# A change to a kernel

A Trainium2 kernel in Tile. Each change is traced through the code before it is run; then its result is given, and at the end why.

## The inputs

From the reference program:

~~~python
D_MODEL = 1024
BATCH = 1
SEQ = 256
DEPTH = 2
HEAD_DIM = 64
N_Q_HEADS = 16
N_KV_HEADS = 4
GROUP = N_Q_HEADS // N_KV_HEADS
WINDOW = 128
BLOCK = 128
ROT_DIM = HEAD_DIM // 4
ROPE_THETA = 500000.0
Q_WIDTH = N_Q_HEADS * HEAD_DIM
KV_WIDTH = N_KV_HEADS * HEAD_DIM
D_RNN = 1024
RNN_BLOCKS = 16
RNN_BW = D_RNN // RNN_BLOCKS
CONV_WIDTH = 4
LRU_C = 8.0
POOL_WINDOWS = (2, 4, 8, 16)
N_POOL_GROUPS = len(POOL_WINDOWS)
D_POOL = 1024
POOL_GW = D_POOL // N_POOL_GROUPS
N_BRANCHES = 3
D_FF = 4 * D_MODEL
EPS = 1e-6
NEG_INF = -1e30
D_IN = Q_WIDTH + 2 * KV_WIDTH + 2 * D_RNN + D_POOL + N_BRANCHES * D_MODEL
SPLITS = tuple(np.cumsum([Q_WIDTH, KV_WIDTH, KV_WIDTH, D_RNN, D_RNN, D_POOL]).tolist())
kernel_name = "hybrid_swa_rglru_pool_gated_block"
_drawn_inputs = setup_inputs
def setup_inputs(seed: int = 0) -> dict:
    key = jax.random.key(seed)
    ks = jax.random.split(key, 24)
    f32 = jnp.float32
    def nrm(k, shape, fan_in):
        return jax.random.normal(k, shape, f32) * (fan_in ** -0.5)
    def gain(k, shape):
        return 1.0 + 0.05 * jax.random.normal(k, shape, f32)
    L = DEPTH
    a0 = jax.random.uniform(ks[11], (L, D_RNN), f32, 0.9, 0.999)
    return {
        "x": jax.random.normal(ks[0], (BATCH, SEQ, D_MODEL), f32),
        "norm_mix_pre": gain(ks[1], (L, D_MODEL)),
        "norm_mix_post": gain(ks[2], (L, D_MODEL)),
        "w_in": nrm(ks[3], (L, D_MODEL, D_IN), D_MODEL),
        "attn_sinks": 0.5 * jax.random.normal(ks[4], (L, N_Q_HEADS), f32),
        "w_attn_br": nrm(ks[5], (L, Q_WIDTH, D_MODEL), Q_WIDTH),
        "conv_w": nrm(ks[6], (L, CONV_WIDTH, D_RNN), CONV_WIDTH),
        "conv_b": 0.01 * jax.random.normal(ks[7], (L, D_RNN), f32),
        "w_rg_a": nrm(ks[8], (L, RNN_BLOCKS, RNN_BW, RNN_BW), RNN_BW),
        "b_rg_a": 0.01 * jax.random.normal(ks[9], (L, D_RNN), f32),
        "w_rg_i": nrm(ks[10], (L, RNN_BLOCKS, RNN_BW, RNN_BW), RNN_BW),
        "b_rg_i": 0.01 * jax.random.normal(ks[12], (L, D_RNN), f32),
        "lru_lambda": jnp.log(a0) - jnp.log1p(-a0),
        "w_rnn_br": nrm(ks[13], (L, D_RNN, D_MODEL), D_RNN),
        "w_pool_groups": nrm(ks[14], (L, N_POOL_GROUPS, POOL_GW, POOL_GW), POOL_GW),
        "pool_scale": gain(ks[15], (L, D_POOL)),
        "w_pool_br": nrm(ks[16], (L, D_POOL, D_MODEL), D_POOL),
        "w_out": nrm(ks[17], (L, D_MODEL, D_MODEL), D_MODEL),
        "norm_mlp_pre": gain(ks[18], (L, D_MODEL)),
        "norm_mlp_post": gain(ks[19], (L, D_MODEL)),
        "w_mlp_up": nrm(ks[20], (L, D_MODEL, D_FF), D_MODEL),
        "w_mlp_down": nrm(ks[21], (L, D_FF, D_MODEL), D_FF),
    }
def setup_inputs(seed=0):
    import zlib
    import numpy as np
    out = dict(_drawn_inputs(seed))
    spreads = {}
    factors = {'attn_sinks': 4.217, 'conv_b': 4.258, 'b_rg_a': 62.322, 'b_rg_i': 39.283}
    for name, (base, spread) in spreads.items():
        noise = np.random.default_rng([zlib.crc32(name.encode()), seed]).standard_normal(out[name].shape)
        drawn = base * np.exp(spread * noise) if base else spread * noise
        out[name] = __import__('jax').numpy.asarray(drawn.astype(out[name].dtype))
    for name, factor in factors.items():
        out[name] = (out[name] * factor).astype(out[name].dtype)
    return out
~~~

## The kernel

This version passes the check below. Parts that the changes do not touch are left out, as marked.

~~~python
from contextlib import ExitStack
import numpy as np
import concourse.bacc as bacc
import concourse.bass as bass
import concourse.tile as tile
from concourse import mybir
from concourse.bass_utils import run_bass_kernel_spmd
F32 = mybir.dt.float32
F32R = mybir.dt.float32r
AF = mybir.ActivationFunctionType
ALU = mybir.AluOpType
PSUM = bass.MemoryType.PSUM
L = 2
D = 1024
T = 256
P = 128
NC_ = 8
EPS = 1e-6
WINDOWS = (2, 4, 8, 16)
HU_COLS = 1024
SQRT_2_PI = 0.7978845608028654
PG_PRE, PG_MLP, PCONVW, PCONVB, PBA, PBI, PLAM, PSCALE, PSINK = 0, 8, 16, 48, 56, 64, 72, 80, 88
NPAR = 104
def trunk(ctx, tc, x, wts, rgw, par, gpost, ctab, out):
    nc = tc.nc
    V, A, PE = nc.vector, nc.scalar, nc.tensor
    const = ctx.enter_context(tc.tile_pool(name="const", bufs=1))
    raws = ctx.enter_context(tc.tile_pool(name="raws", bufs=4))
    his = ctx.enter_context(tc.tile_pool(name="his", bufs=6))
    los = ctx.enter_context(tc.tile_pool(name="los", bufs=6))
    acts = ctx.enter_context(tc.tile_pool(name="acts", bufs=3))
    tmp = ctx.enter_context(tc.tile_pool(name="tmp", bufs=28))
    gpool = ctx.enter_context(tc.tile_pool(name="gpool", bufs=1))
    small = ctx.enter_context(tc.tile_pool(name="small", bufs=24))
    pa = ctx.enter_context(tc.tile_pool(name="pa", bufs=4, space=PSUM))
    pb = ctx.enter_context(tc.tile_pool(name="pb", bufs=4, space=PSUM))
    def ttile(shape, dt=F32, nm="t"):
        return tmp.tile(shape, dt, tag="t", name=nm)
    def stile(n, nm="s"):
        return small.tile([P, 16], F32, tag="s", name=nm)[:, 0:n]
    def bank(shape, nm="ps"):
        return pb.tile(shape, F32, tag="b", name=nm)
    def abank(shape, nm="pa"):
        return pa.tile(shape, F32, tag="a", name=nm)
    def split(hi, lo, src, scale=None):
        if scale is None:
            A.activation(hi, src, AF.Copy)
            V.tensor_tensor(out=lo, in0=src, in1=hi.bitcast(F32), op=ALU.subtract)
        else:
            A.activation(hi, src, AF.Copy, scale=scale)
            V.scalar_tensor_tensor(out=lo, in0=src, scalar=scale, in1=hi.bitcast(F32),
                                   op0=ALU.mult, op1=ALU.subtract)
    def mm3(o, lh, ll, rh, rl, start, stop, **kw):
        PE.matmul(o, lh, rh, start=start, stop=False, **kw)
# ... lines 55 to 73 stand in the diff
    def load_to(n):
        while st["load"] < min(n, NHU):
            i = st["load"]
            r = raws.tile([P, HU_COLS], F32, tag="raw", name=f"raw{i}")
            nc.sync.dma_start(r[:], wts[i])
            raw_t[i] = r
            st["load"] += 1
    def split_to(n):
        while st["split"] < min(n, NHU):
            i = st["split"]
            load_to(i + 1)
            r = raw_t.pop(i)
            wh = his.tile([P, HU_COLS], F32R, tag="wh", name=f"wh{i}")
            wl = los.tile([P, HU_COLS], F32R, tag="wl", name=f"wl{i}")
            split(wh[:], wl[:], r[:])
            hu_t[i] = (wh, wl)
            st["split"] += 1
        load_to(n + 3)
    def take(n):
        split_to(st["use"] + n)
        r = [hu_t.pop(st["use"] + i) for i in range(n)]
        st["use"] += n
# ... lines 96 to 101 stand in the diff
    def channel_consts():
        V.tensor_scalar(hb[:], prm[:, :, PBA:PBA + 16], 0.5, None, op0=ALU.mult)
        lam = prm[:, :, PLAM:PLAM + 8]
        c1 = stile(16).rearrange("p (l c) -> p l c", l=L)
        e = stile(16).rearrange("p (l c) -> p l c", l=L)
        s = stile(16).rearrange("p (l c) -> p l c", l=L)
        z = stile(16).rearrange("p (l c) -> p l c", l=L)
        q = stile(16).rearrange("p (l c) -> p l c", l=L)
        mx = stile(16).rearrange("p (l c) -> p l c", l=L)
        V.tensor_scalar(c1, lam, -1.0, None, op0=ALU.mult)
        V.tensor_scalar(mx, c1, 0.0, None, op0=ALU.max)
        V.tensor_tensor(out=c1, in0=c1, in1=lam, op=ALU.min)
        A.activation(e, c1, AF.Exp)
        V.tensor_scalar(s, e, 2.0, None, op0=ALU.add)
        V.reciprocal(z, s)
        V.tensor_tensor(out=s, in0=e, in1=z, op=ALU.mult)
        V.tensor_tensor(out=z, in0=s, in1=s, op=ALU.mult)
        V.tensor_scalar(q, z, 1.0 / 17, 1.0 / 15, op0=ALU.mult, op1=ALU.add)
        for n in (13, 11, 9, 7, 5, 3, 1):
            V.tensor_tensor(out=q, in0=q, in1=z, op=ALU.mult)
            V.tensor_scalar(q, q, 1.0 / n, None, op0=ALU.add)
        V.tensor_tensor(out=q, in0=q, in1=s, op=ALU.mult)
        V.scalar_tensor_tensor(out=q, in0=q, scalar=2.0, in1=mx, op0=ALU.mult, op1=ALU.add)
        V.tensor_scalar(kk[:], q, 2.0, None, op0=ALU.mult)
        V.tensor_scalar(nk2[:], q, -4.0, None, op0=ALU.mult)
    def to_features(tt, gain, hi, lo):
        for half in range(2):
            ps = bank([P, 4, P])
            for j in range(4):
                c = half * 4 + j
                PE.transpose(ps[:, j, :], h[:, tt, c * P:(c + 1) * P], ident)
            for j in range(4):
                c = half * 4 + j
                split(hi[:, c, tt * P:(tt + 1) * P], lo[:, c, tt * P:(tt + 1) * P], ps[:, j, :],
                      scale=gain[:, c:c + 1])
    def sumsq(srcs, scale=1.0):
        ss = stile(2)
        for i, s in enumerate(srcs):
            junk = ttile([P, 512], nm="junk")
            A.activation(junk[:], s, AF.Square, scale=scale, accum_out=ss[:, i:i + 1])
        tot = stile(1)
        V.tensor_tensor(out=tot, in0=ss[:, 0:1], in1=ss[:, 1:2], op=ALU.add)
        return tot
    def rsqrt(tot):
        sd = stile(1)
        r = stile(1)
        A.activation(sd, tot, AF.Sqrt, scale=1.0 / D, bias=eps)
        V.reciprocal(r, sd)
        return r
    def halves(tt):
        return [h[:, tt, 0:512], h[:, tt, 512:1024]]
    def add_normed(tt, banks, rs, gB):
        for nh in range(2):
            sl = slice(nh * 512, (nh + 1) * 512)
            t = ttile([P, 512], nm="pn")
            V.scalar_tensor_tensor(out=t[:], in0=banks[nh][:], scalar=rs, in1=gB[:, sl],
                                   op0=ALU.mult, op1=ALU.mult)
            V.tensor_tensor(out=h[:, tt, sl], in0=h[:, tt, sl], in1=t[:], op=ALU.add)
    def new_pair(nm):
        return (acts.tile([P, NC_, T], F32R, tag="hi", name=nm + "h"),
                acts.tile([P, NC_, T], F32R, tag="lo", name=nm + "l"))
    def w_unit(hus, xh, xl):
        ps = bank([P, 2, T])
        for n in range(2):
            for i, (wh, wl) in enumerate(hus):
                a = wh.rearrange("p (k n) -> p k n", k=4)
                b = wl.rearrange("p (k n) -> p k n", k=4)
                for k in range(4):
                    c = 4 * i + k
                    mm3(ps[:, n, :], a[:, k, n * P:(n + 1) * P], b[:, k, n * P:(n + 1) * P],
                        xh[:, c, :], xl[:, c, :], c == 0, c == 7)
        return ps
    def s_hu(ps, hu, xh, xl, c0, tt, start, stop):
        wh, wl = hu
        a = wh.rearrange("p (k n) -> p k n", k=2)
        b = wl.rearrange("p (k n) -> p k n", k=2)
        for k in range(2):
            tsl = slice(tt * P, (tt + 1) * P)
            mm3(ps, xh[:, c0 + k, tsl], xl[:, c0 + k, tsl], a[:, k, :], b[:, k, :],
                start and k == 0, stop and k == 1)
    uh = ul = None
    rstd = [None, None]
    def pre_mix(tt, l):
# ... lines 185 to 205 stand in the diff
            t2 = ttile([P, nh, 16], nm="rt2")
            V.tensor_tensor(out=t1[:], in0=x16, in1=cos_t[tt][:, 0:nh, :], op=ALU.mult)
            V.tensor_tensor(out=t2[:, :, 0:8], in0=t3[:, :, 8:16], in1=sin_t[tt][:, 0:nh, 0:8], op=ALU.mult)
            V.tensor_tensor(out=t2[:, :, 8:16], in0=t3[:, :, 0:8], in1=sin_t[tt][:, 0:nh, 8:16], op=ALU.mult)
            V.tensor_tensor(out=x16, in0=t1[:], in1=t2[:], op=ALU.add)
        def qkv_chunk(ch):
            hus = take(4)
            toks = []
            for tt in range(2):
# ... lines 215 to 220 stand in the diff
                t = ttile([P, 512], nm="qkv")
                A.activation(t[:], ps[:], AF.Copy, scale=rstd[tt] if ch == 0 else r8[tt])
# ... lines 223 to 228 stand in the diff
            ps = bank([P, 2, T])
            for j in range(2):
                for tt in range(2):
                    PE.transpose(ps[:, j, tt * P:(tt + 1) * P], toks[tt][:, (c0 + j) * P:(c0 + j + 1) * P], ident)
            t = ttile([P, 2, T], nm="qkT")
            A.activation(t[:], ps[:], AF.Copy)
            return t
        def bcast_rstd():
            ps = bank([P, T])
            for tt in range(2):
                dg = ttile([P, P], nm="dg")
                V.tensor_scalar(dg[:], ident, rstd[tt], None, op0=ALU.mult)
                PE.matmul(ps[:, tt * P:(tt + 1) * P], ones, dg[:], start=True, stop=True)
# ... lines 242 to 248 stand in the diff
                m = stile(8)
                snk = prm[:, l, PSINK + 8 * a:PSINK + 8 * a + 8]
                w = T if blk else P
                mk = mask if blk else mask[:, P:T]
                hp = 2 if blk else 4
                nb = 8 // hp
                sc = [abank([P, hp, w]) for _ in range(nb)]
                for j in range(4):
                    for b in range(2):
# ... lines 258 to 264 stand in the diff
                        hd = i * hp + j
                        V.tensor_tensor_reduce(out=ps[:, j, :], in0=ps[:, j, :], in1=mk, scale=1.0,
                                               scalar=snk[:, hd:hd + 1], op0=ALU.add, op1=ALU.max,
                                               accum_out=m[:, hd:hd + 1])
                negm = stile(8)
                V.tensor_scalar(negm, m, -1.0, None, op0=ALU.mult)
                es = stile(8)
                V.tensor_tensor(out=es, in0=snk, in1=m, op=ALU.subtract)
                sums = stile(8)
                pt = []
                for i in range(nb):
                    pr = ttile([P, hp, w], nm="pr")
                    for j in range(hp):
                        hd = i * hp + j
                        A.activation(pr[:, j, :], sc[i][:, j, :], AF.Exp, bias=negm[:, hd:hd + 1],
                                     accum_out=sums[:, hd:hd + 1])
                    pt.append(pr)
                A.activation(es, es, AF.Exp)
                V.tensor_tensor(out=sums, in0=sums, in1=es, op=ALU.add)
                rden = stile(8)
                V.reciprocal(rden, sums)
                for i in range(nb):
                    for j in range(hp):
                        hd = i * hp + j
                        V.tensor_scalar(pt[i][:, j, :], pt[i][:, j, :], rden[:, hd:hd + 1], None, op0=ALU.mult)
                g8["p"] = lambda hd: pt[hd // hp][:, hd % hp, :]
            def transp():
                for kt in range(2 if blk else 1):
                    for b in range(2):
                        ps = bank([P, 4, P])
                        for g in range(4):
                            PE.transpose(ps[:, g, :], g8["p"](4 * b + g)[:, kt * P:(kt + 1) * P], ident)
                        t = ttile([P, 4, P], nm="pT")
                        A.activation(t[:], ps[:], AF.Copy)
                        g8[b, kt] = t
            def pv():
                ps = bank([P, 4, P])
                nk = 2 if blk else 1
                for b in range(2):
                    for kt in range(nk):
                        kv = 2 * a + b
                        PE.matmul(ps[b * 64:b * 64 + 64, :, :], vt[kt][:, 256 + kv * 64:256 + kv * 64 + 64],
                                  g8[b, kt][:], start=(kt == 0), stop=(kt == nk - 1))
# ... lines 308 to 332 stand in the diff
            s = xp
            sh = 1
            lo_ix = 0
            while sh < w:
                lo_ix += sh
                s2 = ttile([P, 2, 272], nm="sw")
                V.tensor_tensor(out=s2[:, :, lo_ix:272], in0=s[:, :, lo_ix:272], in1=s[:, :, lo_ix - sh:272 - sh],
                                op=ALU.add)
                s = s2
                sh *= 2
            pd = ttile([P, 2, T], nm="pd")
            V.scalar_tensor_tensor(out=pd[:], in0=s[:, :, 16:272], scalar=1.0 / w, in1=xp[:, :, 16:272],
                                   op0=ALU.mult, op1=ALU.subtract)
            fx = ttile([P, 2, 16], nm="fx")
            V.tensor_tensor(out=fx[:, :, 0:w], in0=s[:, :, 16:16 + w],
                            in1=rcnt[:, 0:w].unsqueeze(1).to_broadcast([P, 2, w]), op=ALU.mult)
            V.tensor_tensor(out=pd[:, :, 0:w], in0=fx[:, :, 0:w], in1=xp[:, :, 16:16 + w], op=ALU.subtract)
            ph = ttile([P, 2, T], F32R, nm="ph")
            pl = ttile([P, 2, T], F32R, nm="pl")
# ... lines 352 to 399 stand in the diff
            A.activation(y2[:], y[:], AF.Square)
            V.tensor_scalar(y2[:], y2[:], 0.044715, 1.0, op0=ALU.mult, op1=ALU.add)
            V.tensor_tensor(out=y2[:], in0=y2[:], in1=y[:], op=ALU.mult)
            A.activation(y2[:], y2[:], AF.Tanh, scale=SQRT_2_PI)
            V.scalar_tensor_tensor(out=y[:], in0=y2[:], scalar=1.0, in1=y[:], op0=ALU.add, op1=ALU.mult)
            gel.append(y)
            ahead()
        rnh, rnl = new_pair("rn")
        tails = []
        def rnn_tail(j, t, av, v):
            A.activation(t[:], t[:], AF.Sqrt, scale=0.25)
            V.tensor_tensor(out=v[:], in0=v[:], in1=t[:], op=ALU.mult)
            for n in range(2):
# ... lines 413 to 436 stand in the diff
            for gi, dst in ((0, tr), (1, ti)):
                pg = bank([P, 2, T])
                for n in range(2):
                    PE.matmul(pg[:, n, :], rg[:, gi, n, :], xc[:, n, :], start=True, stop=True)
                for n in range(2):
                    c = 2 * j + n
                    A.activation(dst[:, n, :], pg[:, n, :], AF.Tanh, scale=0.5,
                                 bias=hb[:, l, 8 * gi + c:8 * gi + c + 1])
            V.tensor_scalar(tr[:], tr[:], 1.0, 0.0, op0=ALU.add, op1=ALU.max)
            for n in range(2):
                c = 2 * j + n
                A.activation(av[:, n, :], tr[:, n, :], AF.Exp, scale=nk2[:, l, c:c + 1])
                A.activation(tr[:, n, :], tr[:, n, :], AF.Tanh, scale=kk[:, l, c:c + 1])
            V.scalar_tensor_tensor(out=ti[:], in0=ti[:], scalar=1.0, in1=xc[:], op0=ALU.add, op1=ALU.mult)
            V.scalar_tensor_tensor(out=ti[:], in0=av[:], scalar=1.0, in1=ti[:], op0=ALU.add, op1=ALU.mult)
            tails.append((j, tr, av, ti))
# ... lines 453 to 460 stand in the diff
        gB = gpool.tile([P, D], F32, tag="g", name="gB")
        nc.sync.dma_start(gB[:], gpost[l, 0])
        mix = [[abank([P, 512]) for _ in range(2)] for _ in range(2)]
        for i in range(4):
            hu, = take(1)
            for tt in range(2):
                s_hu(mix[tt][0][:], hu, mh, ml, 2 * i, tt, i == 0, i == 3)
            ahead()
# ... lines 469 to 486 stand in the diff
        yb = [[abank([P, 512]) for _ in range(2)] for _ in range(2)]
        def new_hidden():
            return (acts.tile([P, 2, 4, T], F32R, tag="hi", name="hid"))
# ... lines 490 to 495 stand in the diff
                    for i in range(2):
                        a = hus[2 * u + i][0].rearrange("p (k n) -> p k n", k=4)
                        b = hus[2 * u + i][1].rearrange("p (k n) -> p k n", k=4)
                        for k in range(4):
                            c = 4 * i + k
# ... lines 501 to 519 stand in the diff
                split(hid[:, 0, 2 * u:2 * u + 2, :], hid[:, 1, 2 * u:2 * u + 2, :], z[:])
                ahead()
            return hid
        def down(fc, hid):
            for nh in range(2):
                for i in range(2):
                    hu, = take(1)
                    for tt in range(2):
                        s_hu(yb[tt][nh][:], hu, hid[:, 0], hid[:, 1], 2 * i, tt, fc == 0 and i == 0, False)
                    ahead()
        hid = up_first()
        for fc in range(1, 8):
            nxt = up(fc)
            down(fc - 1, hid)
            hid = nxt
# ... lines 535 to 551 stand in the diff
    return w.reshape(2, 4, P, n, 256).transpose(3, 0, 2, 1, 4).reshape(2 * n, P, HU_COLS)
def _s_units(w):
    kh, n = w.shape[0] // 256, w.shape[1] // 512
    return w.reshape(kh, 2, P, n, 512).transpose(3, 0, 2, 1, 4).reshape(n, kh, P, HU_COLS)
def _cols(v):
# ... lines 557 to 563 stand in the diff
    c[:, 256:512] = np.where((k <= q + P) & (k > q), 0.0, -1e30)
    c[:, 512:528] = (1.0 / np.arange(1, 17)).astype(np.float32)
    inv = np.float32(500000.0) ** (-np.arange(0, 16, 2, dtype=np.float32) / np.float32(16))
    ang = np.arange(T, dtype=np.float32)[:, None] * inv[None, :].astype(np.float32)
    cos, sin = np.cos(ang), np.sin(ang)
    for i in range(2):
# ... lines 570 to 576 stand in the diff
    units, rg, par, gp = [], [], [], []
    for l in range(L):
        w = i["w_in"][l]
        o = np.cumsum([0, 1024, 256, 256, 1024, 1024, 1024, 1024, 1024, 1024])
        q, kv, xr, yr, pp = w[:, :1024][:, qc], w[:, 1024:1536], w[:, o[3]:o[4]], w[:, o[4]:o[5]], w[:, o[5]:o[6]]
        ga, gr, gpl = w[:, o[6]:o[7]], w[:, o[7]:o[8]], w[:, o[8]:o[9]]
        units.append(_s_units(kv)[0])
# ... lines 584 to 594 stand in the diff
        gated(gr, i["w_rnn_br"][l])
        for u in _s_units(i["w_out"][l]):
            units.append(u)
        up = _w_units(i["w_mlp_up"][l]).reshape(8, 4, P, HU_COLS)
        dn = _s_units(i["w_mlp_down"][l]).reshape(2, 8, 2, P, HU_COLS).transpose(1, 0, 2, 3, 4).reshape(8, 4, P, HU_COLS)
        units.append(up[0])
        for f in range(1, 8):
            units.append(up[f])
            units.append(dn[f - 1])
        units.append(dn[7])
        blk = np.zeros((4, P, 2, 2, P), np.float32)
        for gi, nm in enumerate(("w_rg_a", "w_rg_i")):
            for b in range(16):
                c, s = b // 2, (b % 2) * 64
                blk[c // 2, s:s + 64, gi, c % 2, s:s + 64] = i[nm][l][b]
        rg.append(blk)
        par.append(np.concatenate(
            [_cols(i["norm_mix_pre"][l]), _cols(i["norm_mlp_pre"][l])]
            + [_cols(i["conv_w"][l][t]) for t in range(4)]
            + [_cols(i[n][l]) for n in ("conv_b", "b_rg_a", "b_rg_i", "lru_lambda", "pool_scale")]
            + [np.broadcast_to(i["attn_sinks"][l], (P, 16))], axis=1))
        gp.append([np.broadcast_to(i[n][l], (P, D)) for n in ("norm_mix_post", "norm_mlp_post")])
    f = np.ascontiguousarray
    return {
        "x": f(i["x"].reshape(T, D)),
        "wts": f(np.concatenate(units, 0)),
        "rgw": f(np.stack(rg)),
        "par": f(np.stack(par, 1)),
        "gpost": f(np.array(gp)),
        "ctab": _constants(),
    }
def kernel(**inputs):
    arrays = _layout({k: np.asarray(v) for k, v in inputs.items()})
    nc = bacc.Bacc("TRN2", target_bir_lowering=False, num_devices=1)
    args = [nc.dram_tensor(n, a.shape, mybir.dt.from_np(a.dtype), kind="ExternalInput").ap()
            for n, a in arrays.items()]
    out = nc.dram_tensor("out", (T, D), F32, kind="ExternalOutput").ap()
# ... lines 632 to 634 left out
    return r.results[0]["out"].reshape(1, T, D)
~~~

## The check

Each version is built for the chip and then run in the instruction-level simulator with its race detector on. The run must end, and the outputs must be finite and agree with the reference within bounds. A version can fail by a data race, a semaphore race, a deadlock, NaN or inf, wrong values, a read of memory that it has not written, or a refusal by the build. The simulator fills memory that was never written with NaN and refuses most reads of bytes that still belong to an earlier tile. Tile gives a tile its slot at its first write; tiles of one tag take their slots in the order in which the code first writes them, while other ready work may be reordered; a deadlock over slots is found when the kernel is built.

## Change 1, to the kernel above

~~~diff
--- before.py
+++ after.py
@@ -55,19 +55,22 @@
         PE.matmul(o, lh, rl, start=False, stop=False, **kw)
         PE.matmul(o, ll, rh, start=False, stop=stop, **kw)
     h = const.tile([P, 2, D], F32, name="h")
-    for tt in range(2):
-        nc.sync.dma_start(h[:, tt, :], x[tt * P:(tt + 1) * P, :])
+    idt = const.tile([P, P], F32, name="idt")
     cst = const.tile([P, ctab.shape[1]], F32, name="cst")
     prm = const.tile([P, L, NPAR], F32, name="prm")
-    ident = cst[:, 0:128]
+    nc.sync.dma_start(h[:, 0, 0:512], x[0:P, 0:512])
+    nc.scalar.dma_start(idt[:], ctab[:, 0:P])
+    nc.sync.dma_start(h[:, 0, 512:1024], x[0:P, 512:1024])
+    nc.scalar.dma_start(prm[:], par)
+    ident = idt[:]
     ones = cst[:, 128:256]
     mask = cst[:, 256:512]
     rcnt = cst[:, 512:528]
     cos_t = [cst[:, 528 + 128 * i:528 + 128 * (i + 1)].rearrange("p (h d) -> p h d", d=16) for i in range(2)]
     sin_t = [cst[:, 784 + 128 * i:784 + 128 * (i + 1)].rearrange("p (h d) -> p h d", d=16) for i in range(2)]
-    eps = cst[:, 1040:1041]
-    nc.sync.dma_start(cst[:], ctab)
-    nc.sync.dma_start(prm[:], par)
+    ept = const.tile([P, 1], F32, name="ept")
+    V.memset(ept[:], EPS)
+    eps = ept[:]
     NHU = wts.shape[0]
     st = {"load": 0, "split": 0, "use": 0}
     raw_t, hu_t = {}, {}
@@ -96,6 +99,19 @@
         return r
     def ahead():
         split_to(st["use"] + 2)
+    clock = {"n": 0}
+    due = []
+    def later(d, fn):
+        due.append((clock["n"] + d, fn))
+    def tick():
+        clock["n"] += 1
+        run = [f for n, f in due if n <= clock["n"]]
+        due[:] = [(n, f) for n, f in due if n > clock["n"]]
+        for f in run:
+            f()
+    def flush():
+        while due:
+            tick()
     hb = const.tile([P, L, 16], F32, name="hb")
     kk = const.tile([P, L, 8], F32, name="kk")
     nk2 = const.tile([P, L, 8], F32, name="nk2")
@@ -185,21 +201,18 @@
         to_features(tt, prm[:, l, PG_PRE:PG_PRE + 8], uh, ul)
         rstd[tt] = rsqrt(sumsq(halves(tt)))
     uh, ul = new_pair("u")
+    load_to(1)
+    pre_mix(0, 0)
+    load_to(2)
+    nc.sync.dma_start(h[:, 1, :], x[P:T, :])
     split_to(2)
-    for tt in range(2):
-        pre_mix(tt, 0)
-    channel_consts()
+    nc.scalar.dma_start(cst[:], ctab)
+    pending = [lambda: pre_mix(1, 0)]
     for l in range(L):
-        side = []
-        def step(n=1):
-            for _ in range(n):
-                if side:
-                    side.pop(0)()
         qT = {}
         vt = []
-        kT = None
+        kTs, rBs = [], []
         r8 = [None, None]
-        rB = None
         def rope(t3, tt, nh):
             x16 = t3[:, :, 0:16]
             t1 = ttile([P, nh, 16], nm="rt1")
@@ -215,6 +228,10 @@
                 ps = bank([P, 512])
                 for i in range(4):
                     s_hu(ps[:], hus[i], uh, ul, 2 * i, tt, i == 0, i == 3)
+                    if i == 2 and tt == 0:
+                        for f in pending:
+                            f()
+                        pending.clear()
                 if ch > 0 and r8[tt] is None:
                     r8[tt] = stile(1)
                     V.tensor_scalar(r8[tt], rstd[tt], 0.125, None, op0=ALU.mult)
@@ -223,6 +240,7 @@
                 n = 4 if ch == 0 else 8
                 rope(t[:, 0:n * 64].rearrange("p (h d) -> p h d", d=64), tt, n)
                 toks.append(t)
+                tick()
             ahead()
             return toks
         def transpose_qk(toks, c0):
@@ -242,7 +260,6 @@
             t = ttile([P, T], nm="rB")
             A.activation(t[:], ps[:], AF.Copy)
             return t
-        ath = atl = None
         def attn_group(a, blk):
             g8 = {}
             def scores():
@@ -258,7 +275,7 @@
                         hd = 4 * b + j
                         rows = slice(b * 64, b * 64 + 64)
                         PE.matmul(sc[hd // hp][:, hd % hp, :], qT[a, j // 2][rows, j % 2, blk * P:(blk + 1) * P],
-                                  kT[rows, a, 0:w], start=True, stop=True)
+                                  kTs[0][rows, a, 0:w], start=True, stop=True)
                 for i in range(nb):
                     ps = sc[i]
                     for j in range(hp):
@@ -308,25 +325,31 @@
                 sl = slice(blk * P, (blk + 1) * P)
                 split(ath[:, 4 * a:4 * a + 4, sl], atl[:, 4 * a:4 * a + 4, sl], ps[:])
             return [scores, transp, pv]
-        toks = qkv_chunk(0)
-        vt = toks
-        kT = transpose_qk(toks, 0)
-        rB = bcast_rstd()
+        vt = qkv_chunk(0)
+        if l == 0:
+            channel_consts()
+        def after_kv():
+            kTs.append(transpose_qk(vt, 0))
+            rBs.append(bcast_rstd())
+        later(1, after_kv)
         ath, atl = new_pair("at")
+        def q_transposes(a, toks):
+            for gp in range(2):
+                qT[a, gp] = transpose_qk(toks, 2 * gp)
         for a in range(2):
             toks = qkv_chunk(1 + a)
-            for gp in range(2):
-                qT[a, gp] = transpose_qk(toks, 2 * gp)
-            for blk in range(2):
-                side += attn_group(a, blk)
-            if a == 0:
-                step(1)
+            later(1, lambda a=a, toks=toks: q_transposes(a, toks))
+        for gi in range(4):
+            sc_, tr_, pv_ = attn_group(gi // 2, gi % 2)
+            later(3 + 4 * gi, sc_)
+            later(5 + 4 * gi, tr_)
+            later(7 + 4 * gi, pv_)
         def rBb():
-            return rB.unsqueeze(1).to_broadcast([P, 2, T])
+            return rBs[0].unsqueeze(1).to_broadcast([P, 2, T])
         pooled = []
         for j, w in enumerate(WINDOWS):
             ps = w_unit(take(2), uh, ul)
-            step()
+            tick()
             xp = ttile([P, 2, 272], nm="xp")
             nc.gpsimd.memset(xp[:, :, 0:16], 0.0)
             V.tensor_tensor(out=xp[:, :, 16:272], in0=ps[:], in1=rBb(), op=ALU.mult)
@@ -352,48 +375,58 @@
             split(ph[:], pl[:], pd[:])
             pooled.append((ph, pl))
             ahead()
+        merged = []
+        def gate():
+            ps = w_unit(take(2), uh, ul)
+            tick()
+            th = ttile([P, 2, T], nm="th")
+            V.tensor_tensor(out=th[:], in0=ps[:], in1=rBb(), op=ALU.mult)
+            A.activation(th[:], th[:], AF.Tanh, scale=0.5)
+            ahead()
+            return th
+        def project(j, th, xh, xl, last):
+            ps2 = w_unit(take(2), xh, xl)
+            tick()
+            if len(merged) < 4:
+                mg = ttile([P, 2, T], nm="mg")
+                V.scalar_tensor_tensor(out=mg[:], in0=th[:], scalar=1.0, in1=ps2[:], op0=ALU.add, op1=ALU.mult)
+                merged.append(mg)
+            else:
+                V.scalar_tensor_tensor(out=th[:], in0=th[:], scalar=1.0, in1=ps2[:], op0=ALU.add, op1=ALU.mult)
+                V.tensor_tensor(out=merged[j][:], in0=merged[j][:], in1=th[:], op=ALU.add)
+            if last:
+                split(mh[:, 2 * j:2 * j + 2, :], ml[:, 2 * j:2 * j + 2, :], merged[j][:], scale=0.5)
+            ahead()
+        def branch(xh, xl, last=False, first=None):
+            ths = [gate()]
+            if first:
+                first()
+            for j in range(4):
+                if j < 3:
+                    ths.append(gate())
+                project(j, ths[j], xh, xl, last)
         pmh, pml = new_pair("pm")
-        for i in range(2):
-            (wh, wl), = take(1)
-            a4 = wh.rearrange("p (g k n) -> p g k n", g=2, k=2)
-            b4 = wl.rearrange("p (g k n) -> p g k n", g=2, k=2)
-            for gg in range(2):
-                g = 2 * i + gg
-                ps = bank([P, 2, T])
-                for n in range(2):
-                    for k in range(2):
-                        mm3(ps[:, n, :], a4[:, gg, k, n * P:(n + 1) * P], b4[:, gg, k, n * P:(n + 1) * P],
-                            pooled[g][0][:, k, :], pooled[g][1][:, k, :], k == 0, k == 1)
-                for n in range(2):
-                    c = 2 * g + n
-                    split(pmh[:, c, :], pml[:, c, :], ps[:, n, :], scale=prm[:, l, PSCALE + c:PSCALE + c + 1])
-            ahead()
-        merged = []
-        def branch(xh, xl, last=False):
-            for j in range(4):
-                ps = w_unit(take(2), uh, ul)
-                step()
-                th = ttile([P, 2, T], nm="th")
-                V.tensor_tensor(out=th[:], in0=ps[:], in1=rBb(), op=ALU.mult)
-                A.activation(th[:], th[:], AF.Tanh, scale=0.5)
+        def pool_groups():
+            for i in range(2):
+                (wh, wl), = take(1)
+                a4 = wh.rearrange("p (g k n) -> p g k n", g=2, k=2)
+                b4 = wl.rearrange("p (g k n) -> p g k n", g=2, k=2)
+                for gg in range(2):
+                    g = 2 * i + gg
+                    ps = bank([P, 2, T])
+                    for n in range(2):
+                        for k in range(2):
+                            mm3(ps[:, n, :], a4[:, gg, k, n * P:(n + 1) * P], b4[:, gg, k, n * P:(n + 1) * P],
+                                pooled[g][0][:, k, :], pooled[g][1][:, k, :], k == 0, k == 1)
+                    for n in range(2):
+                        c = 2 * g + n
+                        split(pmh[:, c, :], pml[:, c, :], ps[:, n, :], scale=prm[:, l, PSCALE + c:PSCALE + c + 1])
                 ahead()
-                ps2 = w_unit(take(2), xh, xl)
-                step()
-                if len(merged) < 4:
-                    mg = ttile([P, 2, T], nm="mg")
-                    V.scalar_tensor_tensor(out=mg[:], in0=th[:], scalar=1.0, in1=ps2[:], op0=ALU.add, op1=ALU.mult)
-                    merged.append(mg)
-                else:
-                    V.scalar_tensor_tensor(out=th[:], in0=th[:], scalar=1.0, in1=ps2[:], op0=ALU.add, op1=ALU.mult)
-                    V.tensor_tensor(out=merged[j][:], in0=merged[j][:], in1=th[:], op=ALU.add)
-                if last:
-                    split(mh[:, 2 * j:2 * j + 2, :], ml[:, 2 * j:2 * j + 2, :], merged[j][:], scale=0.5)
-                ahead()
-        branch(pmh, pml)
+        branch(pmh, pml, first=pool_groups)
         gel = []
         for j in range(4):
             ps = w_unit(take(2), uh, ul)
-            step()
+            tick()
             y = ttile([P, 2, T], nm="yr")
             V.tensor_tensor(out=y[:], in0=ps[:], in1=rBb(), op=ALU.mult)
             y2 = ttile([P, 2, T], nm="y2")
@@ -413,24 +446,7 @@
                 V.tensor_tensor_scan(v[:, n, :], av[:, n, :], v[:, n, :], 0.0, ALU.mult, ALU.add)
             V.tensor_tensor(out=v[:], in0=v[:], in1=gel[j][:], op=ALU.mult)
             split(rnh[:, 2 * j:2 * j + 2, :], rnl[:, 2 * j:2 * j + 2, :], v[:], scale=0.5)
-        for j in range(4):
-            rg = ttile([P, 2, 2, P], nm="rg")
-            nc.sync.dma_start(rg[:], rgw[l, j])
-            ps = w_unit(take(2), uh, ul)
-            step()
-            xp = ttile([P, 2, 272], nm="xr")
-            nc.gpsimd.memset(xp[:, :, 0:3], 0.0)
-            V.tensor_tensor(out=xp[:, :, 3:259], in0=ps[:], in1=rBb(), op=ALU.mult)
-            xc = ttile([P, 2, T], nm="xc")
-            for n in range(2):
-                c = 2 * j + n
-                A.activation(xc[:, n, :], xp[:, n, 0:T], AF.Identity,
-                             scale=prm[:, l, PCONVW + c:PCONVW + c + 1], bias=prm[:, l, PCONVB + c:PCONVB + c + 1])
-                for k in range(1, 4):
-                    V.scalar_tensor_tensor(out=xc[:, n, :], in0=xp[:, n, k:k + T],
-                                           scalar=prm[:, l, PCONVW + 8 * k + c:PCONVW + 8 * k + c + 1],
-                                           in1=xc[:, n, :], op0=ALU.mult, op1=ALU.add)
-            ahead()
+        def rnn_gates(j, rg, xc):
             tr = ttile([P, 2, T], nm="tr")
             ti = ttile([P, 2, T], nm="ti")
             av = ttile([P, 2, T], nm="av")
@@ -453,8 +469,26 @@
             if j % 2 == 1:
                 for tl in tails:
                     rnn_tail(*tl)
-                tails = []
-        step(99)
+                tails.clear()
+        for j in range(4):
+            rg = ttile([P, 2, 2, P], nm="rg")
+            nc.sync.dma_start(rg[:], rgw[l, j])
+            ps = w_unit(take(2), uh, ul)
+            tick()
+            xp = ttile([P, 2, 272], nm="xr")
+            nc.gpsimd.memset(xp[:, :, 0:3], 0.0)
+            V.tensor_tensor(out=xp[:, :, 3:259], in0=ps[:], in1=rBb(), op=ALU.mult)
+            xc = ttile([P, 2, T], nm="xc")
+            for n in range(2):
+                c = 2 * j + n
+                A.activation(xc[:, n, :], xp[:, n, 0:T], AF.Identity,
+                             scale=prm[:, l, PCONVW + c:PCONVW + c + 1], bias=prm[:, l, PCONVB + c:PCONVB + c + 1])
+                for k in range(1, 4):
+                    V.scalar_tensor_tensor(out=xc[:, n, :], in0=xp[:, n, k:k + T],
+                                           scalar=prm[:, l, PCONVW + 8 * k + c:PCONVW + 8 * k + c + 1],
+                                           in1=xc[:, n, :], op0=ALU.mult, op1=ALU.add)
+            ahead()
+            later(1, lambda j=j, rg=rg, xc=xc: rnn_gates(j, rg, xc))
         branch(ath, atl)
         mh, ml = new_pair("mg")
         branch(rnh, rnl, last=True)
@@ -469,18 +503,22 @@
         hus = take(4)
         uh, ul = new_pair("m")
         msq = [None, None]
-        for tt in range(2):
-            for i in range(4):
-                s_hu(mix[tt][1][:], hus[i], mh, ml, 2 * i, tt, i == 0, i == 3)
+        def mix_chain(tt):
             rs = rsqrt(sumsq([mix[tt][0][:], mix[tt][1][:]]))
             add_normed(tt, mix[tt], rs, gB)
+        def mlp_in(tt):
             to_features(tt, prm[:, l, PG_MLP:PG_MLP + 8], uh, ul)
-        for tt in range(2):
             tot = sumsq(halves(tt))
             V.tensor_scalar(tot, tot, 1.0 / D, EPS, op0=ALU.mult, op1=ALU.add)
             r2 = stile(1)
             V.reciprocal(r2, tot)
             msq[tt] = r2
+        for tt in range(2):
+            for i in range(4):
+                s_hu(mix[tt][1][:], hus[i], mh, ml, 2 * i, tt, i == 0, i == 3)
+                if tt == 1 and i == 2:
+                    mlp_in(0)
+            mix_chain(tt)
         ahead()
         gB = gpool.tile([P, D], F32, tag="g", name="gB2")
         nc.sync.dma_start(gB[:], gpost[l, 1])
@@ -490,6 +528,12 @@
         def up_first():
             hus = take(4)
             hid = new_hidden()
+            zs = []
+            def hidden_T(tt):
+                p2 = bank([P, 4, P])
+                for j in range(4):
+                    PE.transpose(p2[:, j, :], zs[tt][:, j * P:(j + 1) * P], ident)
+                split(hid[:, 0, :, tt * P:(tt + 1) * P], hid[:, 1, :, tt * P:(tt + 1) * P], p2[:])
             for tt in range(2):
                 ps = bank([P, 512])
                 for u in range(2):
@@ -501,19 +545,21 @@
                             tsl = slice(tt * P, (tt + 1) * P)
                             mm3(ps[:, u * 256:(u + 1) * 256], uh[:, c, tsl], ul[:, c, tsl], a[:, k, :], b[:, k, :],
                                 c == 0, c == 7)
+                        if tt == 0 and u == 1 and i == 0:
+                            mlp_in(1)
                 z = ttile([P, 512], nm="z")
                 A.activation(z[:], ps[:], AF.Relu)
                 V.tensor_tensor(out=z[:], in0=z[:], in1=z[:], op=ALU.mult)
-                p2 = bank([P, 4, P])
-                for j in range(4):
-                    PE.transpose(p2[:, j, :], z[:, j * P:(j + 1) * P], ident)
-                split(hid[:, 0, :, tt * P:(tt + 1) * P], hid[:, 1, :, tt * P:(tt + 1) * P], p2[:])
+                zs.append(z)
+            later(1, lambda: hidden_T(0))
+            later(1, lambda: hidden_T(1))
             ahead()
             return hid
         def up(fc):
             hid = new_hidden()
             for u in range(2):
                 ps = w_unit(take(2), uh, ul)
+                tick()
                 z = ttile([P, 2, T], nm="z")
                 A.activation(z[:], ps[:], AF.Relu)
                 A.activation(z[:], z[:], AF.Square)
@@ -535,17 +581,21 @@
         hus = take(4)
         if l + 1 < L:
             uh, ul = new_pair("u")
+        def mlp_chain(tt):
+            rs = rsqrt(sumsq([yb[tt][0][:], yb[tt][1][:]], scale=msq[tt]))
+            V.tensor_tensor(out=rs, in0=rs, in1=msq[tt], op=ALU.mult)
+            add_normed(tt, yb[tt], rs, gB)
         for tt in range(2):
             for nh in range(2):
                 for i in range(2):
                     s_hu(yb[tt][nh][:], hus[2 * nh + i], hid[:, 0], hid[:, 1], 2 * i, tt, False, i == 1)
-            rs = rsqrt(sumsq([yb[tt][0][:], yb[tt][1][:]], scale=msq[tt]))
-            V.tensor_tensor(out=rs, in0=rs, in1=msq[tt], op=ALU.mult)
-            add_normed(tt, yb[tt], rs, gB)
-            if l + 1 < L:
-                pre_mix(tt, l + 1)
-            else:
+                    if tt == 1 and nh == 1 and i == 0 and l + 1 < L:
+                        pre_mix(0, l + 1)
+            mlp_chain(tt)
+            if l + 1 == L:
                 nc.sync.dma_start(out[tt * P:(tt + 1) * P, :], h[:, tt, :])
+        if l + 1 < L:
+            pending.append(lambda l=l: pre_mix(1, l + 1))
         ahead()
 def _w_units(w):
     n = w.shape[1] // 256
@@ -557,7 +607,7 @@
     return np.asarray(v).reshape(-1, P).T
 _HEADS = [8 * a + 4 * b + g for a in range(2) for g in range(4) for b in range(2)]
 def _constants():
-    c = np.zeros((P, 1041), np.float32)
+    c = np.zeros((P, 1040), np.float32)
     c[:, 0:128] = np.eye(P)
     c[:, 128:256] = 1.0
     q, k = np.arange(P)[:, None], np.arange(T)[None, :]
@@ -570,7 +620,6 @@
         sl = slice(i * P, (i + 1) * P)
         c[:, 528 + 128 * i:656 + 128 * i] = np.tile(np.concatenate([cos[sl], cos[sl]], 1), (1, 8))
         c[:, 784 + 128 * i:912 + 128 * i] = np.tile(np.concatenate([-sin[sl], sin[sl]], 1), (1, 8))
-    c[:, 1040] = EPS
     return c
 def _layout(i):
     qc = np.concatenate([np.arange(hd * 64, hd * 64 + 64) for hd in _HEADS])
@@ -584,11 +633,16 @@
         for u in _s_units(q):
             units.append(u)
         units.append(_w_units(pp))
-        units.append(i["w_pool_groups"][l].reshape(2, 2, 2, P, 256).transpose(0, 3, 1, 2, 4).reshape(2, P, HU_COLS))
-        def gated(g, b):
-            a, c = _w_units(g).reshape(4, 2, P, HU_COLS), _w_units(b).reshape(4, 2, P, HU_COLS)
-            units.append(np.stack([a, c], 1).reshape(16, P, HU_COLS))
-        gated(gpl, i["w_pool_br"][l])
+        pg = i["w_pool_groups"][l].reshape(2, 2, 2, P, 256).transpose(0, 3, 1, 2, 4).reshape(2, P, HU_COLS)
+        def gated(g, b, first=()):
+            g, b = _w_units(g).reshape(4, 2, P, HU_COLS), _w_units(b).reshape(4, 2, P, HU_COLS)
+            units.append(g[0])
+            units.extend(first)
+            for j in range(4):
+                if j < 3:
+                    units.append(g[j + 1])
+                units.append(b[j])
+        gated(gpl, i["w_pool_br"][l], [pg])
         units.append(_w_units(yr))
         units.append(_w_units(xr))
         gated(ga, i["w_attn_br"][l][qc])
~~~

### Trace

1. Hunks in order.
 - Setup: `idt` (512 B) and `ept` (4 B) added; `h` and `prm` DMAs reordered; `cst` shrinks to 1040 columns.
 - `clock`, `due`, `later`, `tick`, `flush` added.
 - Start-up: `pre_mix(0, 0)`, late `cst` load, `pending`.
 - `qkv_chunk`: `pending` runs at `i == 2`, `tt == 0`; a tick after each `tt`.
 - Attention uses `kTs[0]`, and its stages are queued by `later`.
 - Pool loop ticks; `gate`/`project`/`branch` are skewed; `pool_groups` sits inside the first branch.
 - `rnn_gates` is deferred by one tick.
 - Mix and MLP: `mix_chain`, `mlp_in`, `hidden_T`, `mlp_chain`, `pending` for the next layer.
 - `_constants` and `_layout`: width and unit order.

2. Who writes the new constants? `idt` is filled by `nc.scalar.dma_start(idt[:], ctab[:, 0:P])`, and columns 0:128 hold `np.eye(P)`. `ept` gets `V.memset(ept[:], EPS)` before `rsqrt` uses `bias=eps`. `prm` is loaded before `pre_mix(0, 0)` scales by it. `ones`, `mask`, `rcnt`, `cos_t`, `sin_t` are views of `cst`; the DMA is written before the layer loop, and their first reader is `rope` in chunk 0. Array and tile are both 1040 wide through `ctab.shape[1]`. `h[:, 1, :]` is loaded before the pending `pre_mix(1, 0)` reads it.

3. Weight order. Does the skewed loop take units in packed order? The kernel takes gate 0 (2), pool groups (1+1), then gate 1, project 0, gate 2, project 1, gate 3, project 2, project 3. The packing emits `g[0]`, then `first` = `[pg]` (2 units), then `g[1], b[0], g[2], b[1], g[3], b[2], b[3]`. Each piece is `[2, P, HU_COLS]`. The other two branches have empty `first`. No callback calls `take`, so ticks cannot disturb the count. These sequences agree.

4. Weight slots. The `wh`/`wl` tags have 6 slots. `take(4)` plus `ahead()` makes 6, and `ahead()` is always written after the matmuls that read the taken units. A gate holds 2 and prefetches 2. Closed.

5. Tick schedule, layer 0. Chunk 0 gives ticks 1 and 2; `after_kv` is due at 3. Chunk 1 gives 3 and 4: `kTs` and `rBs` are filled at 3. `q_transposes(0)` runs at 5, `q_transposes(1)` is due at 7. Registration at clock 6 puts scores/transp/pv at 9/11/13, 13/15/17, 17/19/21, 21/23/25. Pool takes ticks 7 to 10, first branch 11 to 18, `yr` 19 to 22, `xr` 23 to 26, attention branch 27 to 34. `qT[1, *]` exists from tick 7, read first at 17. `rBs[0]` exists from 3, read first in pool trip 0. The last `pv` is at 25, and the first `project` reading `ath` is at tick 29. At equal due numbers `pv` was appended first, so `pv(0)` precedes `scores(1)`.

6. Does an undrained callback reach a reader? `rnn_gates` for j = 0..3 run at 24, 25, 26, 27. Tails 2 and 3 therefore run in the first gate of `branch(ath, atl)`, before `branch(rnh, rnl, last=True)`. `j`, `rg`, `xc` are bound as defaults. `tails.clear()` replaces the rebinding that a nested function could not do. `flush` is never called, yet nothing remains due: `hidden_T(0)` and `hidden_T(1)` run at the first tick of `up(1)`, before `down(0, hid)` reads `hid`.

7. `tmp`, 28 slots, tiles live in code order. Tick 10: `vt` 2, kT 1, rB 1, `qT` 4, `pr` 2, pooled 6 earlier, plus `xp`, `s`, `pd`, `fx`, `ph`, `pl`, not all live together: at most 22. Tick 15: 2+1+1, `qT` 2, `pr` 4 and `pT` 4, merged 1, ths about 3: 18. Tick 23: `vt` 2, rB 1, merged 4, `gel` 4, `rg` 1, `pr` 4, `pT` 4: 20. Tick 24: `vt` 2, rB, `pT` 4, merged 4, `gel` 4, `rg` 2, `xc` 1, `tr`/`ti`/`av` 3: 21. Tick 25 frees six with the last `pv`, then adds three. Below 28, so no cycle over this tag.

8. `acts`, 3 slots per tag. By first write: u, pm (after tick 11), at (tick 13). pm ends with tick 18's project, so rn at tick 25 takes its slot. at ends before mg is first written; u is still read by the gates of the last branch, giving u, rn, mg. m is first written in `mlp_in(0)` while mg is read; u and rn are finished. MLP holds m and two hidden tiles; the next u is written by `pre_mix(0, l + 1)` while only the last hidden tile is needed. Never four.

9. PSUM. Tag `b` has 4 banks. The open accumulation in `qkv_chunk`, or `up_first`, holds one while `to_features` uses two. A tick inside `gate` holds `ps` plus callback banks, each evicted in its own callback, one or two at a time. Could an interleaved transpose clear an open sum's written-bits? The Trainium skill's PSUM page states clearing acts per 2 KiB bank and quadrant, and each live tile owns its bank, so the open group is untouched. In `up_first` the u = 0 group is finished before u = 1 starts in the same bank. Tag `a`: scores use at most 4, all read before mix; yb follows `mix_chain(1)`.

10. Token-half dependencies. `mlp_in(0)` at `tt == 1`, i = 2 follows `mix_chain(0)`. `mlp_in(1)` comes in `up_first` with `tt == 0`, whose matmuls read only columns 0:128 through `tsl`; columns 128:256 are filled before `tt = 1`. `msq[1]` is set there, well before `mlp_chain`. `pre_mix(0, l + 1)` follows `mlp_chain(0)`, after `new_pair("u")`, so the closure resolves to the new pair. `pre_mix(1, l + 1)` runs in chunk 0 before `rstd[1]` is used at `tt = 1`. `gB` is rebound to `gB2` only after `mix_chain(1)`.

11. Small and shared resources. `s` has 24 slots; `rstd`, `r8`, six constants temporaries or five score statistics stay far below. `channel_consts` now runs after chunk 0 but before `hb`, `kk`, `nk2` are read at tick 24. The `gB` DMAs on the sync queue wait only on code-earlier work. No surviving `step`, `side`, `kT` or `rB` use appears in the printed code (the `rB` tile name is only a label).

12. Weighing. The riskiest new access is the deferred last `rnn_gates`, whose tail writes `rnh` inside another branch; the `tick()` in `gate` at 27 closes it before the rn branch. Next is the live count in `tmp`, at most about 22 of 28. Nothing found fails, so the forecast is a run that matches the reference, with residual doubt for scheduling under deeper interleaving.

Verdict before the run: it passes the check (chance of passing: 90 in 100).

### Result

The version passed the check.

## Why change 1 passed

A near version read memory that it had not written, or went out of bounds:

~~~text
RuntimeError: Attempt to read data for sbuf tensor cst_87 (id: 8) accessed memory that's uninitialized
~~~

From that version to this one (the hunks that bear on the fault; one other is left out):

~~~diff
--- before.py
+++ after.py
@@ -69,5 +69,7 @@
     cos_t = [cst[:, 528 + 128 * i:528 + 128 * (i + 1)].rearrange("p (h d) -> p h d", d=16) for i in range(2)]
     sin_t = [cst[:, 784 + 128 * i:784 + 128 * (i + 1)].rearrange("p (h d) -> p h d", d=16) for i in range(2)]
-    eps = cst[:, 1040:1041]
+    ept = const.tile([P, 1], F32, name="ept")
+    V.memset(ept[:], EPS)
+    eps = ept[:]
     NHU = wts.shape[0]
     st = {"load": 0, "split": 0, "use": 0}
@@ -606,5 +608,5 @@
 _HEADS = [8 * a + 4 * b + g for a in range(2) for g in range(4) for b in range(2)]
 def _constants():
-    c = np.zeros((P, 1041), np.float32)
+    c = np.zeros((P, 1040), np.float32)
     c[:, 0:128] = np.eye(P)
     c[:, 128:256] = 1.0
@@ -619,5 +621,4 @@
         c[:, 528 + 128 * i:656 + 128 * i] = np.tile(np.concatenate([cos[sl], cos[sl]], 1), (1, 8))
         c[:, 784 + 128 * i:912 + 128 * i] = np.tile(np.concatenate([-sin[sl], sin[sl]], 1), (1, 8))
-    c[:, 1040] = EPS
     return c
 def _layout(i):
~~~

The easiest place to break is the first norm. `pre_mix(0, 0)` is now written before `nc.scalar.dma_start(cst[:], ctab)`, and its `rsqrt` reads `eps` as the bias of the `AF.Sqrt` activation. The rule, from the checker as the task states it and the message shows, is that bytes such as an activation's bias must be written before the read.

The passing version sets `V.memset(ept[:], EPS)` and `eps = ept[:]` ahead of that call. Its other early constant, `ident`, has its own tile `idt`, filled by its own DMA.

The near version differs here only in `eps = cst[:, 1040:1041]`, with column 1040 filled by `_constants`. The late `cst` load is not in the difference, so it stood there too. The message names tensor `cst_87` as uninitialized. It does not name the reader; likely it is this `AF.Sqrt` bias. In the kernel before the change the same `eps` slice was safe because `nc.sync.dma_start(cst[:], ctab)` was written before any `pre_mix`.

Every other `cst` view is first read after the late load, for instance `cos_t` in `rope`. The narrowing to 1040 columns is consistent, since the tile takes `ctab.shape[1]`.

On a chip. No chip run of this version is shown, and a pass in the simulator leaves that open.

The trace in hindsight. The forecast was right. Step 2 decided it: it paired `idt`, `ept` and the remaining `cst` views each with a writer ahead of its first reader. One count is off. Step 7, "ths about 3" at tick 15: `project` 0 consumed its tile at tick 13, so two are live and the sum is 17, not 18; the bound of 22 at tick 10 stands. The tick table, the unit order and the slot orders recount as written. Step 12 ranked the deferred `rnn_gates` as riskiest and left the moved `cst` load unnamed, though step 2 had closed it. The result settles the open doubt about deadlock over slots in the build.

To carry over. When the load of a packed constants tile is moved later, list every view of it and check that each view's first reader, including a bias operand inside a helper, comes after the load or has its own written tile.
